# A change to a kernel

A Trainium2 kernel in Tile. Each change is traced through the code before it is run; then its result is given, and at the end why.

## The inputs

From the reference program:

~~~python
D_MODEL = 1024
BATCH = 1
SEQ = 256
DEPTH = 2
CHUNK = 64
Q_BLOCK = 128
HEAD_DIM = 64
ATTN_HEADS = D_MODEL // 128
CONV_GROUPS = D_MODEL // 256
HGRN_HEADS = D_MODEL // 256
CONV_WIDTH = 3
ATTN_W = ATTN_HEADS * HEAD_DIM
CONV_C = CONV_GROUPS * HEAD_DIM
HGRN_W = HGRN_HEADS * HEAD_DIM
D_MIX = ATTN_W + CONV_C + HGRN_W
IN_SIZES = (ATTN_W, ATTN_W, ATTN_W, ATTN_HEADS,
            CONV_C, CONV_C, CONV_C,
            HGRN_W, HGRN_W, HGRN_W, HGRN_W)
D_IN = sum(IN_SIZES)
IN_SPLITS = [int(v) for v in np.cumsum(IN_SIZES)[:-1]]
D_FF = (7 * D_MODEL) // 2
N_EXPERTS = 8
TOP_K = 2
N_DENSE = (DEPTH + 1) // 2
N_MOE = DEPTH // 2
EPS = 1e-6
FORGET_BIAS_MEAN = 3.0
MASK_VALUE = -1e30
MASK_LOG_DECAY = -1e4
TINY = 1e-30
kernel_name = "hybrid_fox_shortconv_hgrn2_moe"
_drawn_inputs = setup_inputs
def setup_inputs(seed: int = 0) -> dict:
    key = jax.random.key(seed)
    ks = jax.random.split(key, 24)
    f32 = jnp.float32
    nrm = lambda k, shape, s: jax.random.normal(k, shape, f32) * s
    return {
        "x": nrm(ks[0], (BATCH, SEQ, D_MODEL), 1.0),
        "norm_mix": 1.0 + nrm(ks[1], (DEPTH, D_MODEL), 0.02),
        "w_in": nrm(ks[2], (DEPTH, D_MODEL, D_IN), D_MODEL ** -0.5),
        "attn_f_bias": FORGET_BIAS_MEAN + nrm(ks[3], (DEPTH, ATTN_HEADS), 0.1),
        "q_norm_gain": 1.0 + nrm(ks[4], (DEPTH, HEAD_DIM), 0.02),
        "k_norm_gain": 1.0 + nrm(ks[5], (DEPTH, HEAD_DIM), 0.02),
        "conv_w": nrm(ks[6], (DEPTH, CONV_WIDTH, CONV_C), CONV_WIDTH ** -0.5),
        "hgrn_lb_logits": nrm(ks[7], (DEPTH, HGRN_W), 0.1),
        "mix_out_gain": 1.0 + nrm(ks[8], (DEPTH, D_MIX), 0.02),
        "w_out": nrm(ks[9], (DEPTH, D_MIX, D_MODEL), D_MIX ** -0.5),
        "norm_ffn": 1.0 + nrm(ks[10], (DEPTH, D_MODEL), 0.02),
        "ffn_w_gate": nrm(ks[11], (N_DENSE, D_MODEL, D_FF), D_MODEL ** -0.5),
        "ffn_w_up": nrm(ks[12], (N_DENSE, D_MODEL, D_FF), D_MODEL ** -0.5),
        "ffn_w_down": nrm(ks[13], (N_DENSE, D_FF, D_MODEL), D_FF ** -0.5),
        "moe_router_w": nrm(ks[14], (N_MOE, D_MODEL, N_EXPERTS), D_MODEL ** -0.5),
        "moe_router_b": nrm(ks[15], (N_MOE, N_EXPERTS), 0.01),
        "moe_w_gate": nrm(ks[16], (N_MOE, N_EXPERTS, D_MODEL, D_FF), D_MODEL ** -0.5),
        "moe_w_up": nrm(ks[17], (N_MOE, N_EXPERTS, D_MODEL, D_FF), D_MODEL ** -0.5),
        "moe_w_down": nrm(ks[18], (N_MOE, N_EXPERTS, D_FF, D_MODEL), D_FF ** -0.5),
    }
def setup_inputs(seed=0):
    import zlib
    import numpy as np
    out = dict(_drawn_inputs(seed))
    spreads = {}
    factors = {'hgrn_lb_logits': 7.13, 'moe_router_b': 14.768, 'k_norm_gain': 2.909}
    for name, (base, spread) in spreads.items():
        noise = np.random.default_rng([zlib.crc32(name.encode()), seed]).standard_normal(out[name].shape)
        drawn = base * np.exp(spread * noise) if base else spread * noise
        out[name] = __import__('jax').numpy.asarray(drawn.astype(out[name].dtype))
    for name, factor in factors.items():
        out[name] = (out[name] * factor).astype(out[name].dtype)
    return out
~~~

## The kernel

This version passes the check below. Parts that the changes do not touch are left out, as marked.

~~~python
from contextlib import ExitStack
import concourse.bass as bass
import concourse.tile as tile
from concourse import mybir
F32 = mybir.dt.float32
F32R = mybir.dt.float32r
BF16 = mybir.dt.bfloat16
I32 = mybir.dt.int32
U32 = mybir.dt.uint32
AF = mybir.ActivationFunctionType
ALU = mybir.AluOpType
AX = mybir.AxisListType
PSUM = bass.MemoryType.PSUM
P = 128
D = 1024
T = 256
KT = D // P
DFF = 3584
# ... lines 19 to 28 stand in the diff
SM_GQ = 48
SM_GK = 50
SM_CONV = 52
SM_LB = 64
SM_RB = 68
SM_FB = 76
SM_WF = 78
SM_WR = 206
# ... lines 37 to 58 stand in the diff
                    return
            buf = self.free.pop(0)
            _, a, b = x.shape
            v = buf[0]()[:, :a * b].rearrange("p (a b) -> p a b", a=a)
            n = a // 2 if fine else a
            for j in range(0, a, n):
# ... lines 65 to 100 stand in the diff
        self.banks = self.banks_pool.__enter__()
        self.st = Stream(self.nc, self.raw, parts)
        self.bg = []
    stage = "all"
    TAGS = dict(z=3, lv=2, S=3)
    MOE_TAGS = dict(z=2, lv=2, ls=2, S=2)
    def block(self, i, dt=F32):
        return self.blocks.tile([P, 2048], dt, name=f"b{i}")
    def bank(self, tag="S"):
        return self.banks.tile([P, 512], F32, name=tag, bufs=self.tags[tag])
    def bank2(self, tag="S"):
        return self.bank(tag).rearrange("p (j t) -> p j t", j=2)
    def tick(self, n=1):
        for _ in range(n):
            if self.bg:
                self.bg.pop(0)()
    def load_x(self):
        nc = self.nc
        self.xT = self.res.tile([P, KT, T], F32, name="xT")
# ... lines 120 to 122 left out
        parts = [lambda a=a, b=b: nc.sync.dma_start(self.xT[:, a:b], xv[:, a:b]) for a, b in ((0, 2), (2, 4), (4, 8))]
        parts.pop(0)()
        self.st.between = parts
    def constants(self, scr, itb):
        nc, c, m = self.nc, self.const, self.mconst
        scr, itb = scr.bitcast(I32), itb.bitcast(I32).rearrange("p (k a b) -> p k a b", k=KT, a=2)
# ... lines 129 to 136 stand in the diff
        self.ident = c.tile([P, P], F32, name="ident")
        nc.vector.tensor_scalar(self.ident, jp, 0.0, None, ALU.is_equal)
        def later():
            self.identb = m.tile([P, P], BF16, name="identb")
            nc.vector.tensor_scalar(self.identb, jp, 0.0, None, ALU.is_equal)
            self.causal = m.tile([P, P], BF16, name="causal")
            nc.vector.tensor_scalar(self.causal, jp, 0.0, -1e30, ALU.is_gt, ALU.mult)
            self.before = c.tile([P, P], BF16, name="before")
# ... lines 145 to 147 left out
            nc.gpsimd.iota(it, pattern=[[-2, KT], [1, 16]], base=0, channel_multiplier=0)
            self.E = m.tile([P, KT, 16], F32, name="E")
            nc.vector.tensor_scalar(self.E[0:64], it[0:64], 0.0, 1.0 / 64, ALU.is_equal, ALU.mult)
            nc.vector.tensor_scalar(self.E[64:P], it[64:P], 1.0, 1.0 / 64, ALU.is_equal, ALU.mult)
            nc.gpsimd.iota(itb, pattern=[[2, KT], [1, 2], [0, 64]], base=0, channel_multiplier=-1)
            self.B = m.tile([48, KT, P], F32R, name="B")
# ... lines 154 to 184 left out
            for w in (1, 2, 4, 8, 16, 32, 64):
                n = 64 // w
                mk = m.tile([P, 64], F32, name=f"lm{w}")
                nc.gpsimd.affine_select(mk, onesf, pattern=[[-2 * w, n], [0, w]], compare_op=ALU.is_ge,
                                        fill=0.0, base=0, channel_multiplier=1)
                nc.gpsimd.affine_select(mk, mk, pattern=[[2 * w, n], [0, w]], compare_op=ALU.is_gt,
                                        fill=0.0, base=w, channel_multiplier=-1)
# ... lines 192 to 219 left out
    def split_x(self, col, k, hk):
        nc = self.nc
        hi = hk.tile([P, T], F32R, name="hi")
        lo = hk.tile([P, T], F32R, name="lo")
# ... lines 224 to 231 left out
    def token_scale(self, tmp, out):
# ... lines 233 to 241 left out
        ms = self.bank("lv")
        nc.tensor.matmul(ms[:, :T], self.ones, s[:, 0], start=True, stop=True)
        R = out.tile([P, T], F32, name="R", bufs=1)
# ... lines 245 to 251 left out
    def chunk(self, c, h, banks, ticks=1):
        def part(p, bank):
            wh, wl = self.st.get(c, p)
            for n, (o, cols, *tok) in enumerate(bank):
                for i in range(2):
                    hi, lo = h[2 * p + i]
                    f, e = p + i + n == 0, p == 3 and i == 1
                    if tok:
                        ts, = tok
                        ops = ((hi[:, ts], wh[:, i, cols]), (hi[:, ts], wl[:, i, cols]), (lo[:, ts], wh[:, i, cols]))
                    else:
                        ops = ((wh[:, i, cols], hi), (wh[:, i, cols], lo), (wl[:, i, cols], hi))
                    for m, (a, b) in enumerate(ops):
                        self.mm(o, a, b, f and m == 0, e and m == 2)
# ... lines 266 to 269 left out
        for bank in banks:
# ... lines 271 to 273 left out
    def chunk_t(self, c, h, tiles=4, ticks=1):
# ... lines 275 to 278 left out
    def mm(self, out, lhsT, rhs, start, stop):
        self.nc.tensor.matmul(out, lhsT, rhs, start=start, stop=stop, skip_group_check=True)
    def head_scale(self, a, pool, by=None):
# ... lines 282 to 291 left out
    def plan_mixer(self, l):
# ... lines 293 to 296 left out
        plan = {n: self.st.add(w[:, 0:4, a:b], w[:, 4:8, a:b], fine=(l == 0 and n == "rqf"))
# ... lines 298 to 301 left out
    def mixer(self, l, plan, h, hk, next_col):
        nc, tc = self.nc, self.tc
        with ExitStack() as ctx:
# ... lines 305 to 307 left out
            sml = ctx.enter_context(tc.tile_pool(name="mx_sml", bufs=4))
            return self.mixer_body(l, plan, h, hk, next_col, ta, tl, to, sml)
    def mixer_body(self, l, plan, h, hk, next_col, ta, tl, to, sml):
        nc = self.nc
        tmp = lambda: ta.tile([P, 2, T], F32, name="t2")
        wide = lambda a: a[:, None, :].to_broadcast([P, 2, T])
        flat = lambda a: a.rearrange("p c t -> p (c t)")
        even_odd = (slice(0, 64), slice(64, P))
        toks = (slice(0, P), slice(P, T))
        part = lambda b, i, n: b[:, i * T:(i + n) * T].rearrange("p (c t) -> p c t", c=n)
# ... lines 318 to 328 left out
        R = rt = R2 = None
# ... lines 330 to 340 left out
        zi, zg = self.bank2("z"), self.bank2("z")
# ... lines 342 to 344 left out
        sq, sg = tmp(), tmp()
# ... lines 346 to 403 left out
        mv = [to.tile([P, 2, 2, 2, 64], F32, name="on") for _ in range(2)]
        for t in mv:
            nc.gpsimd.memset(t, 0.0)
        def level(m):
# ... lines 408 to 435 left out
            for u in range(2):
                Av = A[:, u].rearrange("p g (n u m) -> p g n u m", u=2, m=m)[:, :, :, 1]
                mk = self.lmask[m].bitcast(U32).rearrange("p (n m) -> p n m", m=m)
                pv = pl[:, :, u].rearrange("p g (n m) -> p g n m", m=m)
                if m == 1:
                    Av, mk, pv = Av[:, :, :, 0], mk[:, :, 0], pv[:, :, :, 0]
                elif m == 64:
                    Av, mk, pv = Av[:, :, 0], mk[:, 0], pv[:, :, 0]
# ... lines 444 to 459 left out
        def out_norm(k, y):
            s = to.tile([P, 2, T], F32, name="on")
            nc.scalar.activation(s, y, AF.Square)
            ms = self.bank("lv")[:16, :T]
# ... lines 464 to 471 left out
            yn = to.tile([P, 2, T], F32, name="on")
            for j in range(2):
                g = self.sm[:, SM_GOUT + 8 * l + k + j:SM_GOUT + 8 * l + k + j + 1]
                nc.vector.scalar_tensor_tensor(yn[:, j], y[:, j], g, pb[:, j], ALU.mult, ALU.mult)
                hi = hk.tile([P, T], F32R, name="hi")
                lo = hk.tile([P, T], F32R, name="lo")
# ... lines 478 to 488 left out
        ms = self.bank()[:16, :T]
# ... lines 490 to 510 left out
        S = {}
# ... lines 512 to 547 left out
        def over(i):
# ... lines 549 to 561 left out
        nc.vector.tensor_tensor(cx, z[0], wide(R2), ALU.mult)
        nc.vector.tensor_tensor(cb, z[1], wide(R), ALU.mult)
        zc, = self.chunk_t(plan["cc"], h, 2, 2)
# ... lines 565 to 574 left out
        self.tick(len(self.bg))
        out_norm(4, yc)
        over(2)
        out_norm(2, ya[:, 2:4])
# ... lines 579 to 585 stand in the diff
    def project(self, z, c, x, first, last):
        def part(r, b):
            wh, wl = self.st.get(c, r)
            hi, lo = x[r]
            for j in (2 * b, 2 * b + 1):
                o, s = z[b][:, j % 2], slice(j * P, (j + 1) * P)
                self.mm(o, wh[:, 0, s], hi, first and r == 0 and j % 2 == 0, False)
                self.mm(o, wh[:, 0, s], lo, False, False)
                self.mm(o, wl[:, 0, s], hi, False, last and r == 3)
        for rs in ((0,), (1,), (2, 3)) if last else ((0,), (1,), (2,), (3,)):
            for b in range(4):
                for r in rs:
                    part(r, b)
    def residual_bank(self, z, b):
        k = slice(2 * b, 2 * b + 2)
# ... lines 601 to 622 left out
    def ffn(self, plan, h, hk, next_col):
        nc, tc = self.nc, self.tc
        g, u, dn = plan
        with ExitStack() as ctx:
            sml = ctx.enter_context(tc.tile_pool(name="ff_sml", bufs=1))
            tp = ctx.enter_context(tc.tile_pool(name="ff_tmp", bufs=4))
            R = None
            def up(b):
                nonlocal R
                zg = self.chunk_t(g[b], h)
                if b == 0:
                    s = self.block(0).rearrange("p (n c t) -> p n c t", n=4, c=2)
                    s = [s[:, n] for n in range(4)]
                    R, _ = self.token_scale(lambda: s.pop(0), sml)
# ... lines 637 to 644 left out
                zu = self.chunk_t(u[b], h)
                out = []
                for i in range(2):
# ... lines 648 to 650 left out
                    al = tp.tile([P, 2, T], F32R, name="al")
                    nc.scalar.activation(ah, a, AF.Copy)
                    nc.vector.tensor_tensor(al, a, ah.bitcast(F32), ALU.subtract)
                    out += [(ah[:, j], al[:, j]) for j in range(2)]
                return out
            y = []
            def down(b, a):
                if b == 0:
                    y.extend(self.bank2(t) for t in ("S", "S", "S", "lv"))
                self.project(y, dn[b], a, b == 0, b == NB - 1)
            prev = up(0)
            for b in range(NB):
                nxt = up(b + 1) if b + 1 < NB else None
                down(b, prev)
                prev = nxt
            return self.residual(y, next_col, hk)
    def plan_moe(self, j):
        d = self.d
        more = [(r, b) for r in range(NBIG) for b in range(NB)]
# ... lines 670 to 678 stand in the diff
        self.expert = {}
        def half(w, r, i, n, c):
            def view(e):
                x = w[j].rearrange("e (k p) c -> e p k c", p=P)[e, :, i:i + n, c]
                return x if r == 0 else x.rearrange("e p k c -> (e p) k c")
            if r == 0:
                return view(0)
# ... lines 686 to 697 stand in the diff
        blocks, steps, plan = plan
        with ExitStack() as ctx:
            big = ctx.enter_context(tc.tile_pool(name="me_big", bufs=1))
            xps = [ctx.enter_context(tc.tile_pool(name=f"me_x{i}", bufs=1)) for i in range(5)]
            yp = ctx.enter_context(tc.tile_pool(name="me_y", bufs=1))
            xbuf = lambda i: xps[i].tile([P, 2, KT, P], F32R, name=f"x{i}")
# ... lines 704 to 710 stand in the diff
            rgates = big.tile([P, 2, NE, 2], F32, name="rgates")
            slot = big.tile([P, 2, NE], F32, name="slot")
            rslot = big.tile([P, 2, NE], F32, name="rslot")
            room = big.tile([P, NE], F32, name="room")
            order = big.tile([P, NE], I32, name="order")
            over = big.tile([P, 1], I32, name="over")
# ... lines 717 to 736 stand in the diff
                for j in range(2):
                    for t in range(2):
                        self.mm(pg[:, j * T:(j + 1) * T], (hth, htl)[n][:, t, (k + j) * P:(k + j + 1) * P], rhs(t),
                                t == 0, t == 1)
                return pg
            def back(Sm, i, r):
                pt = self.bank()
                for t in range(2):
                    nc.tensor.transpose(pt[:, t * P:(t + 1) * P], Sm[:, t, i].bitcast(F32), self.ident)
                for t in range(2):
                    self.mm(pt[:, 2 * P:2 * P + 2], Sm[:, t, i].bitcast(F32), rgates[:, t, r], t == 0, t == 1)
                sT = tp.tile([P, T], F32R, name="sT", bufs=4)
                gs = tp.tile([P, 2], F32, name="gs", bufs=4)
                nc.scalar.activation(sT, pt[:, 0:2 * P], AF.Copy)
                nc.vector.tensor_copy(gs, pt[:, 2 * P:2 * P + 2])
# ... lines 752 to 762 stand in the diff
                        else:
                            nc.vector.tensor_copy(dst, pv[:, :, i])
# ... lines 765 to 771 stand in the diff
                    pv = pv.rearrange("p (j a b) -> p a j b", j=2, a=4)
                    for m in range(2):
                        nc.scalar.activation(pair[m][:, :, k:k + 2, n * 64:(n + 1) * 64], pv[:, 2 * m:2 * m + 2],
                                             AF.Copy)
                return [lambda k=k, n=n: step(k, n) for k in range(0, KT, 2) for n in range(2)]
            order_of = {getattr(mybir.EngineType, n) for n in ("PE", "Activation", "DVE")}
# ... lines 778 to 784 stand in the diff
                low(1, 0)
                for step in first[0:2]:
                    step()
                low(0, 1)
# ... lines 789 to 797 stand in the diff
            for r in range(1, NE):
                self.expert[r] = nc.values_load(order[0:1, r:r + 1], engines=[mybir.EngineType.SP], min_val=0,
                                                max_val=NE - 1)
            tp = ctx.enter_context(tc.tile_pool(name="me_tmp", bufs=1))
            def up_piece(z, n, r, b, h):
                wh, wl = self.st.get(plan[n, r, b], h)
                ks = (2 * h, 2 * h + 1)
                if r < NBIG:
                    ops = [(xs[r][:, i, k], w, k) for i, w in ((0, wh), (1, wh), (0, wl)) for k in ks]
                else:
                    ops = [(xs[r][:, k], w, k) for w in (wh, wl) for k in ks]
# ... lines 809 to 815 stand in the diff
                if r < NBIG:
                    nc.vector.scalar_tensor_tensor(a[0], z, sTs[r][1][:, 1:2], a[0], ALU.mult, ALU.mult)
                else:
                    a.append(tp.tile([P, 512], F32, name="au"))
                    nc.scalar.activation(a[1], z, AF.Copy, scale=sTs[r][1][:, 1:2])
            def turn(r, a, extra=None):
                pt = self.bank()
                if r < NBIG:
                    for q in range(4):
                        nc.tensor.transpose(pt[:, q * P:(q + 1) * P], a[0][:, q * P:(q + 1) * P], self.ident)
                    ah, al = (tp.tile([P, 4, P], F32R, name=n) for n in ("ah", "al"))
                    pv = pt.rearrange("p (r s) -> p r s", r=4)
                    nc.scalar.activation(ah, pv, AF.Copy)
                    nc.vector.tensor_tensor(al, pv, ah.bitcast(F32), ALU.subtract)
                    return ah, al
                pv = pt.rearrange("p (m r s) -> p m r s", m=2, r=4)
# ... lines 832 to 838 stand in the diff
                nc.scalar.activation(x[:, :, 0:64], ac, AF.Copy)
                nc.vector.tensor_tensor(x[:, :, 64:P], ac, x[:, :, 0:64].bitcast(F32), ALU.subtract)
                return x,
            def down_piece(r, b, a, q):
                if b == 0 and q == 0:
                    ys[r] = [self.bank(t) for t in (("lv", "lv") if r < NBIG else ("ls", "ls"))]
                wh, wl = self.st.get(plan["d", r, b], q)
                f, z = b == 0 and q == 0, b == NB - 1 and q == 3
                ops = ((a[0], wh), (a[1], wh), (a[0], wl)) if r < NBIG else ((a[0], wh), (a[0], wl))
                n = len(ops)
                for c, i in ([(c, i) for c in range(2) for i in range(n)] if z else
                             [(c, i) for i in range(n) for c in range(2)]):
                    x, w = ops[i]
                    self.mm(ys[r][c], x[:, q], w[:, 0, c * 512:(c + 1) * 512], f and i == 0, z and i == n - 1)
            def finish(r):
                sT, gs = sTs.pop(r)
                y = ys.pop(r)
# ... lines 856 to 860 left out
                def add(k):
                    pg = self.bank()
                    for j in range(2):
                        s = slice((k + j) % 4 * P, ((k + j) % 4 + 1) * P)
                        for i in range(2):
                            self.mm(pg[:, j * T:(j + 1) * T], y2[:, i, k // 4, s], sT, i == 0, i == 1)
                    nc.vector.tensor_tensor(self.xT[:, k:k + 2], self.xT[:, k:k + 2],
                                            pg.rearrange("p (j t) -> p j t", j=2), ALU.add)
                    if r == NE - 1:
                        self.store(k, 2)
                return [lambda k=k: add(k) for k in range(0, KT, 2)]
            due = {}
            done = 0
            def after(n, *fns):
                for j, fn in enumerate(fns):
                    due.setdefault(done + n + j, []).append(fn)
            def piece(fn, *args):
                nonlocal done
                fn(*args)
                done += 1
                for fn in due.pop(done, []):
                    fn()
            self.st.limit = None
# ... lines 884 to 923 stand in the diff
                        adds = finish(r)
                        if r < NE - 1:
                            after(3, *adds)
                        else:
                            for add in adds:
                                add()
                    if (r, b) == (0, 4):
                        select(rslot, 0, 1)
# ... lines 932 to 939 stand in the diff
        plT = rp.tile([NE, T], F32, name="plT")
        wr = self.sm[:, SM_WR:SM_WR + 64].rearrange("p (k e) -> p k e", e=NE)
        toks = (slice(0, P), slice(P, T))
        pl, ms = self.bank("lv")[:NE, :T], self.bank("lv")[:, 0:2]
        def logits(b):
            for k in (2 * b, 2 * b + 1):
                self.mm(pl, wr[:, k], h[:, k], k == 0, k == KT - 1)
        hp = {}
        def turn(t, g):
            hp[t, g] = self.bank("z" if (t, g) != (1, 1) else "S")
            for k in range(4):
                nc.tensor.transpose(hp[t, g][:, k * P:(k + 1) * P], h[:, 4 * g + k, toks[t]], self.ident)
        sq = ybuf().bitcast(F32).rearrange("p a b (j t) -> p (a b) j t", j=2)
        sq = [sq[:, b] for b in range(4)]
        def scaled(k):
            g = self.sm[:, SM_GFFN + 8 * l + k:SM_GFFN + 8 * l + k + 1]
            if k % 2:
                nc.scalar.activation(h[:, k], self.xT[:, k], AF.Copy, scale=g)
            else:
                nc.vector.tensor_scalar(h[:, k], self.xT[:, k], g, None, ALU.mult)
        def square(b):
            nc.scalar.activation(sq[b], self.xT[:, 2 * b:2 * b + 2], AF.Square)
        def add(b):
            nc.vector.tensor_tensor(sq[0], sq[0], sq[b], ALU.add)
# ... lines 964 to 970 left out
                    scaled(2 * c)
                    scaled(2 * c + 1)
                    logits(c)
# ... lines 974 to 982 stand in the diff
            nc.tensor.transpose(pl[:, t], plT[:, toks[t]], self.ident[:NE, :NE])
        for t, g in ((0, 0), (1, 0), (0, 1)):
            turn(t, g)
        rt = rp.tile([P, 2], F32, name="rt")
        self.rstd(ms, rt, rp.tile([P, 2], F32, name="rtt"))
        def high(t, g):
            s = slice(g * 512, (g + 1) * 512)
            nc.scalar.activation(hth[:, t, s], hp[t, g], AF.Copy)
        for t, g in ((0, 0), (1, 0), (0, 1)):
            high(t, g)
        def low(t, g):
            s = slice(g * 512, (g + 1) * 512)
            nc.vector.tensor_tensor(htl[:, t, s], hp[t, g], hth[:, t, s].bitcast(F32), ALU.subtract)
        lg = rp.tile([P, 2, NE], F32, name="lg")
        top = rp.tile([P, 2, 8], F32, name="top")
        idx = rp.tile([P, 2, 8], U32, name="idx")
# ... lines 999 to 1005 left out
        w = rp.tile([P, 2, 2], F32, name="w")
        nc.vector.tensor_tensor(w[:, :, 1], top[:, :, 1], top[:, :, 0], ALU.subtract)
        nc.scalar.activation(w[:, :, 1], w[:, :, 1], AF.Exp)
        xf = rp.tile([P, 2, 2], F32, name="xf")
        nc.vector.tensor_scalar(xf, idx[:, :, 0:2], 1.0, None, ALU.add)
        e01 = [rp.tile([P, 2, NE], F32, name=f"e{i}") for i in range(2)]
        for i in range(2):
            nc.vector.tensor_tensor(e01[i], iot[:, None, 0:NE].to_broadcast([P, 2, NE]),
                                    xf[:, :, i:i + 1].to_broadcast([P, 2, NE]), ALU.is_equal)
        selb = rp.tile([P, 2, NE], BF16, name="selb")
        nc.vector.tensor_tensor(selb, e01[0], e01[1], ALU.add)
        sel = rp.tile([P, 2, NE], F32, name="sel")
        nc.vector.tensor_tensor(sel, e01[0], e01[1], ALU.add)
        pp = self.bank("lv")
        self.mm(pp[:, 0:8], self.before, selb[:, 0], True, True)
        self.mm(pp[:, 8:16], self.onesb, selb[:, 0], True, False)
# ... lines 1022 to 1027 stand in the diff
        nc.vector.scalar_tensor_tensor(slot, pp[:, 0:16].rearrange("p (t e) -> p t e", t=2), 1.0, sel, ALU.add,
                                       ALU.mult)
# ... lines 1030 to 1036 stand in the diff
                                    key[:, :, None].to_broadcast([P, NE, NE]), ALU.is_ge)
            rank = rp.tile([P, NE], F32, name="rank")
            nc.vector.tensor_reduce(rank, sq8, AX.X, ALU.add)
            perm = rp.tile([P, NE, NE], F32, name="perm")
            nc.vector.tensor_tensor(perm, ids[:, :, None].to_broadcast([P, NE, NE]),
                                    rank[:, None, :].to_broadcast([P, NE, NE]), ALU.is_equal)
            nc.vector.tensor_tensor(sq8, perm, ids[:, None, :].to_broadcast([P, NE, NE]), ALU.mult)
            nc.vector.tensor_reduce(key, sq8, AX.X, ALU.add)
            nc.vector.tensor_scalar(order, key, -1.0, None, ALU.add)
            by = rp.tile([P, 2, NE, NE], F32, name="by")
            def by_rank(out, a):
                nc.vector.tensor_tensor(by, perm[:, None].to_broadcast([P, 2, NE, NE]),
                                        a[:, :, None, :].to_broadcast([P, 2, NE, NE]), ALU.mult)
                nc.vector.tensor_reduce(out, by, AX.X, ALU.add)
            by_rank(rslot, slot)
# ... lines 1052 to 1054 left out
            for i in range(2):
                nc.vector.tensor_tensor(e01[i], e01[i], w[:, :, i:i + 1].to_broadcast([P, 2, NE]), ALU.mult)
            nc.vector.tensor_tensor(gates, e01[0], e01[1], ALU.add)
            by_rank(rgates[:, :, :, 0], gates)
# ... lines 1059 to 1065 stand in the diff
        return low, rest
    def overflow(self, xb, wb, tp, ybuf, S, slot, room, gates, rgates, over, hth, htl, iot):
        nc, d = self.nc, self.d
        n = nc.values_load(over[0:1, 0:1], min_val=0, max_val=T)
        with self.tc.If(n > 0):
            xb, wb, yb = (t.bitcast(F32).rearrange("p a k c -> p (a k c)") for t in (xb, wb, ybuf()))
            a = xb[:, 1536:2048]
            x = xb[:, 0:D].rearrange("p (k c) -> p k c", k=KT)
            n_w = 0
            def weights(w, n):
                nonlocal n_w
                for i in range(0, n, n // 2):
                    v = wb[:, n_w % 2 * D:(n_w % 2 + 1) * D].rearrange("p (a b) -> p a b", a=n // 2)
# ... lines 1079 to 1083 left out
            S = Sr.bitcast(F32)
# ... lines 1085 to 1087 left out
            for e in range(NE):
# ... lines 1089 to 1105 left out
                for b in range(NB):
                    c = slice(b * 512, (b + 1) * 512)
                    zz = []
                    for nm in ("gate", "up"):
                        w = d["moe_w_" + nm][0, e].rearrange("(k p) c -> p k c", p=P)[:, :, c]
                        zz.append(self.bank("z"))
                        for q in range(0, KT, 4):
                            for k, v in weights(w[:, q:q + 4], 4):
                                self.mm(zz[-1], x[:, q + k], v, q + k == 0, q + k == KT - 1)
                    nc.scalar.activation(a, zz[0], AF.Silu, scale=gs[:, 1:2])
                    nc.vector.scalar_tensor_tensor(a, zz[1], gs[:, 1:2], a, ALU.mult, ALU.mult)
                    pa = self.bank()
                    for r in range(4):
                        nc.tensor.transpose(pa[:, r * P:(r + 1) * P], a[:, r * P:(r + 1) * P], self.ident)
                    aT = tp.tile([P, 4, P], F32, name="ah")
                    nc.vector.tensor_copy(aT, pa.rearrange("p (r s) -> p r s", r=4))
                    w = d["moe_w_down"][0, e, c].rearrange("(r p) c -> p r c", p=P)
                    for q in range(0, 4, 2):
                        for r, v in weights(w[:, q:q + 2], 2):
                            for i in range(2):
                                self.mm(y[i], aT[:, q + r], v[:, i * 512:(i + 1) * 512], b + q + r == 0,
                                        b == NB - 1 and q + r == 3)
                for i in range(2):
                    nc.vector.tensor_scalar(yb[:, i * 512:(i + 1) * 512], y[i], gs[:, 0:1], None, ALU.mult)
                for k in range(KT):
# ... lines 1131 to 1136 stand in the diff
    def run(self):
        self.load_x()
        pm0 = self.plan_mixer(0)
        pf0 = self.plan_ffn(0)
        pm1 = self.plan_mixer(1)
        pe1 = self.plan_moe(0)
        self.st.load()
        with self.tc.tile_pool(name="mconst", bufs=1) as self.mconst, self.tc.tile_pool(name="hk", bufs=10) as hk:
            h = [self.split_x(SM_GMIX, k, hk) for k in range(KT)]
# ... lines 1146 to 1195 left out
~~~

## The check

Each version is built for the chip and then run in the instruction-level simulator with its race detector on. The run must end, and the outputs must be finite and agree with the reference within bounds. A version can fail by a data race, a semaphore race, a deadlock, NaN or inf, wrong values, a read of memory that it has not written, or a refusal by the build. The simulator fills memory that was never written with NaN and refuses most reads of bytes that still belong to an earlier tile. Tile gives a tile its slot at its first write; tiles of one tag take their slots in the order in which the code first writes them, while other ready work may be reordered; a deadlock over slots is found when the kernel is built. The race detector takes semaphore waits and drains, with what follows from them, as order. Queue order serves between TensorE's matmuls and transposes, except in the row-tile case below; on another engine it does not order a compute instruction's write after an earlier compute instruction's read, whatever the distance. It also counts as data races, when nothing orders them, two engines on one PSUM bank and 32-partition quadrant, reads included; two matmuls from different row tiles of one tiling mode into one bank and quadrant; and two Pool instructions in which different Q7 cores both read or both write the same 16 partitions, the cores being counted from each operand's start partition. A wait on an engine's compute instruction covers its earlier compute instructions. Most reads of SBUF or PSUM bytes last written under another tensor's name are refused, padding included.

## Change 1, to the kernel above

~~~diff
--- before.py
+++ after.py
@@ -19,10 +19,11 @@
 NB = DFF // 512
 NE = 8
 EPS = 1e-6
-NBIG = 4
+NBIG = 3
 LEAD = 3
-RAW_BUFS = 4
-PART_BUFS = 3
+RAW_BUFS = 3
+HI_BUFS = 4
+LO_BUFS = 3
 SM_GMIX = 0
 SM_GFFN = 16
 SM_GOUT = 32
@@ -37,22 +38,21 @@
 SM_N = 270
 class Stream:
     def __init__(self, nc, raw, parts):
-        self.nc = nc
+        self.nc, self.parts = nc, parts
         self.free = [(lambda: raw.tile([P, 2048], F32, name="raw"), None)] * RAW_BUFS
-        self.parts = parts
         self.limit = None
-        self.src, self.raw, self.split = [], {}, {}
-        self.n_load = self.n_split = 0
+        self.src, self.raw, self.hi, self.lo = [], {}, {}, {}
+        self.n_load = self.n_hi = self.n_lo = 0
         self.between = []
-    def add(self, *halves, fine=False):
-        self.src += [(x, fine) for x in halves]
+    def add(self, *halves, fine=False, wide=False):
+        self.src += [(x, fine, wide) for x in halves]
         return len(self.src) // 2 - 1
     def more(self, raw, until=None):
         self.free.append((raw, until))
         self.load()
     def load(self):
         while self.free and self.n_load < len(self.src):
-            x, fine = self.src[self.n_load]
+            x, fine, _ = self.src[self.n_load]
             if callable(x):
                 x = x()
                 if x is None:
@@ -65,36 +65,55 @@
                 self.nc.sync.dma_start(v[:, j:j + n], x[:, j:j + n])
                 if self.between:
                     self.between.pop(0)()
-            self.raw[self.n_load] = v, buf, n
+            self.raw[self.n_load] = v, buf
             self.n_load += 1
-    def fill(self):
+    def part(self, n, parts, name):
+        i, h = divmod(n, 2)
+        v, wide = self.raw[i][0], self.src[i][2]
+        a, b = v.shape[1:]
+        if not h:
+            parts[i] = self.parts.tile([P, 2048], F32R, name=name, bufs=dict(whi=HI_BUFS, wlo=LO_BUFS)[name])
+            parts[i] = parts[i][:, :a * b].rearrange("p (a b) -> p a b", a=a)
+        elif wide:
+            return None, None
+        s = slice(0, a) if wide else slice(h * a // 2, (h + 1) * a // 2)
+        return v[:, s], parts[i][:, s]
+    def high(self):
         self.load()
-        v, buf, n = self.raw[self.n_split]
-        a, b = v.shape[1:]
-        hi, lo = (self.parts.tile([P, 2048], F32R, name=m)[:, :a * b].rearrange("p (a b) -> p a b", a=a)
-                  for m in ("whi", "wlo"))
-        for j in range(0, a, n):
-            s = slice(j, j + n)
-            self.nc.scalar.activation(hi[:, s], v[:, s], AF.Copy)
-            self.nc.vector.tensor_tensor(lo[:, s], v[:, s], hi[:, s].bitcast(F32), ALU.subtract)
-        self.split[self.n_split] = (hi, lo)
-        self.n_split += 1
-        if buf[1] is None or self.n_load + len(self.free) + 1 <= buf[1]:
-            self.free.append(buf)
+        x, hi = self.part(self.n_hi, self.hi, "whi")
+        self.n_hi += 1
+        if hi is not None:
+            self.nc.scalar.activation(hi, x, AF.Copy)
+    def low(self):
+        if self.n_hi == self.n_lo:
+            self.high()
+        i, h = divmod(self.n_lo, 2)
+        x, lo = self.part(self.n_lo, self.lo, "wlo")
+        self.n_lo += 1
+        if lo is not None:
+            a = lo.shape[1]
+            self.nc.vector.tensor_tensor(lo, x, self.hi[i][:, h * a:(h + 1) * a].bitcast(F32), ALU.subtract)
+        if h:
+            buf = self.raw.pop(i)[1]
+            if buf[1] is None or self.n_load + len(self.free) < buf[1]:
+                self.free.append(buf)
     def get(self, c, h):
         i, q = 2 * c + h // 2, h % 2
-        while self.n_split < min(i + PART_BUFS - 1 + q, self.limit or len(self.src)):
-            self.fill()
-        hi, lo = self.split[i]
-        n = hi.shape[1] // 2
-        return hi[:, q * n:(q + 1) * n], lo[:, q * n:(q + 1) * n]
+        n = 2 * i + q + 2 * LO_BUFS - 1
+        last = self.limit or 2 * len(self.src)
+        while self.n_lo < min(n, last):
+            self.low()
+        while self.n_hi < min(n + 2 * (HI_BUFS - LO_BUFS), last):
+            self.high()
+        n = self.hi[i].shape[1] // 2
+        return self.hi[i][:, q * n:(q + 1) * n], self.lo[i][:, q * n:(q + 1) * n]
 class Kern:
     def __init__(self, tc, ctx, d):
         self.tc, self.nc, self.d = tc, tc.nc, d
         self.const = ctx.enter_context(tc.tile_pool(name="const", bufs=1))
         self.res = ctx.enter_context(tc.tile_pool(name="res", bufs=1))
         self.raw = ctx.enter_context(tc.tile_pool(name="rawp", bufs=RAW_BUFS))
-        parts = ctx.enter_context(tc.tile_pool(name="parts", bufs=PART_BUFS))
+        parts = ctx.enter_context(tc.tile_pool(name="parts", bufs=1))
         self.blocks = ctx.enter_context(tc.tile_pool(name="blocks", bufs=1))
         self.tags = self.TAGS
         self.banks_pool = tc.tile_pool(name="banks", bufs=1, space=PSUM)
@@ -129,8 +148,10 @@
         jp, it, ith = scr[:, 0:P], scr[:, P:2 * P].rearrange("p (k c) -> p k c", k=KT), scr[:104, 256:264]
         onesf = scr.bitcast(F32)[:, 264:328]
         lbt = scr.bitcast(F32)[:, 328:344]
-        self.ones = c.tile([P, P], F32, name="ones")
+        self.ones = m.tile([P, P], F32, name="ones")
         nc.vector.memset(self.ones, 1.0 / D)
+        self.ones1 = c.tile([P, 1], F32, name="ones1")
+        nc.vector.memset(self.ones1, 1.0 / D)
         self.eps = c.tile([P, 1], F32, name="eps")
         nc.vector.memset(self.eps, EPS)
         nc.gpsimd.iota(jp, pattern=[[1, P]], base=0, channel_multiplier=-1)
@@ -579,7 +600,7 @@
         over(3)
         z = [self.bank2(t) for t in ("z", "z", "z", "S")]
         if next_col is None:
-            self.st.limit = 2 * plan["o"][1][0] + 2
+            self.st.limit = 4 * plan["o"][1][0] + 4
         for c, ks in plan["o"]:
             self.project(z, c, [yh[k] for k in ks], ks[0] == 6, ks[0] != 6)
         return z if next_col is None else self.residual(z, next_col, hk)
@@ -670,9 +691,10 @@
         less = [(r, b) for r in range(NBIG, NE) for b in range(NB)]
         blocks, more = more[:LEAD], more[LEAD:]
         for i, x in enumerate(less):
-            blocks += [x] + more[i:i + 1]
+            at = [min(k * len(more) // (len(less) - 2), len(more)) for k in (i, i + 1)]
+            blocks += [x] + more[at[0]:at[1]]
         n = len(blocks)
-        steps = [("u", 0)] + [s for i in range(1, n) for s in (("u", i), ("d", i - 1))] + [("d", n - 1)]
+        steps = [(k, i - j) for i in range(n + 2) for j, k in enumerate("gud") if 0 <= i - j < n]
         steps.remove(("d", n - 3))
         steps.insert(-2, ("d", n - 3))
         plan = {}
@@ -686,12 +708,13 @@
             return lambda: view(bass.ds(self.expert[r], 1)) if r in self.expert else None
         for kind, i in steps:
             r, b = blocks[i]
-            if kind == "u":
-                for m, w in (("g", d["moe_w_gate"]), ("u", d["moe_w_up"])):
-                    plan[m, r, b] = self.st.add(*(half(w, r, q, 4, slice(b * 512, (b + 1) * 512)) for q in (0, 4)))
+            if kind != "d":
+                w = d["moe_w_gate" if kind == "g" else "moe_w_up"]
+                halves = (half(w, r, q, 4, slice(b * 512, (b + 1) * 512)) for q in (0, 4))
             else:
-                plan["d", r, b] = self.st.add(*(half(d["moe_w_down"], r, 4 * b + q, 2, slice(0, D)) for q in (0, 2)),
-                                              fine=(i == n - 1))
+                halves = (half(d["moe_w_down"], r, 4 * b + q, 2, slice(0, D)) for q in (0, 2))
+            plan[kind, r, b] = self.st.add(*halves, fine=(kind, i) == ("d", n - 1),
+                                           wide=(kind, i) not in (("g", 0), ("d", n - 1)))
         return blocks, steps, plan
     def moe(self, l, plan, z):
         nc, tc = self.nc, self.tc
@@ -704,7 +727,7 @@
             ybuf = lambda: yp.tile([P, 2, 2, 512], F32R, name="y")
             spare = lambda t: t.rearrange("p a k c -> p (a k c)").bitcast(F32)
             self.st.more(lambda: spare(xbuf(3)), 2 * plan["d", 0, 4] + 2)
-            self.st.more(lambda: spare(xbuf(4)), 2 * plan["g", 1, 0])
+            self.st.more(lambda: spare(xbuf(4)), 2 * plan["d", 1, 3] + 2)
             hth = big.tile([P, 2, D], F32R, name="hth")
             htl = big.tile([P, 2, D], F32R, name="htl")
             gates = big.tile([P, 2, NE], F32, name="gates")
@@ -717,20 +740,19 @@
             iot = big.tile([P, P], F32, name="iot")
             nc.gpsimd.iota(iot, pattern=[[1, P]], base=1, channel_multiplier=0,
                            allow_small_or_imprecise_dtypes=True)
-            iot2 = big.tile([P, 2, 64], F32, name="iot2")
-            nc.gpsimd.iota(iot2, pattern=[[0, 2], [1, 64]], base=1, channel_multiplier=0,
-                           allow_small_or_imprecise_dtypes=True)
-            iot2 = iot2.rearrange("p a b -> p (a b)")
+            iot2 = iot[:, None, 0:64].to_broadcast([P, 2, 64])
             both = big.tile([P, 64], F32, name="both")
             nc.vector.tensor_tensor(both, self.ident[:, 0:64], self.ident[:, 64:P], ALU.add)
             S = big.tile([P, 2, 2, P], F32R, name="S")
-            S2 = big.tile([P, 2, NE - NBIG, P], F32R, name="S2")
+            S2 = big.tile([P, 2, NE - 1 - NBIG, P], F32R, name="S2")
             def select(where, i, r):
                 for t in range(2):
                     nc.vector.tensor_scalar(S[:, t, i], iot, where[:, t, r:r + 1], None, ALU.is_equal)
             def select2(r):
                 for t in range(2):
-                    nc.vector.tensor_scalar(S2[:, t, r - NBIG], iot2, rslot[:, t, r:r + 1], None, ALU.is_equal)
+                    out = S2[:, t, r - NBIG] if r < NE - 1 else S[:, t, 1]
+                    nc.vector.tensor_scalar(out.rearrange("p (a b) -> p a b", a=2), iot2, rslot[:, t, r:r + 1], None,
+                                            ALU.is_equal)
             sTs, xs, acts, ys = {}, {}, {}, {}
             def rows(k, n, rhs):
                 pg = self.bank()
@@ -752,11 +774,14 @@
                 sTs[r] = (sT, gs)
             def gather(ranks):
                 for r, x in ranks:
-                    xs[r] = xbuf(x)
+                    xs[r] = xbuf(x) if r < NBIG else xbuf(x)[:, 0]
                 def step(k, n):
                     pv = rows(k, n, lambda t: S[:, t].rearrange("p a b -> p (a b)"))
                     pv = pv.rearrange("p (j a b) -> p j a b", j=2, a=2)
                     for i, (r, _) in enumerate(ranks):
+                        if r >= NBIG:
+                            nc.scalar.activation(xs[r][:, k:k + 2, n * 64:(n + 1) * 64], pv[:, :, i, 0:64], AF.Copy)
+                            continue
                         dst = xs[r][:, n, k:k + 2]
                         if r > 0 or n == 0:
                             nc.scalar.activation(dst, pv[:, :, i], AF.Copy)
@@ -765,7 +790,7 @@
                 return [lambda k=k, n=n: step(k, n) for k in range(0, KT, 2) for n in range(2)]
             def gather2():
                 pair = [xbuf(1), xbuf(2)]
-                for r in range(NBIG, NE):
+                for r in range(NBIG, NE - 1):
                     xs[r] = pair[(r - NBIG) // 2][:, (r - NBIG) % 2]
                 def step(k, n):
                     pv = rows(k, n, lambda t: S2[:, t, :, 0:64])
@@ -778,7 +803,7 @@
             ctx.enter_context(tc.manual_schedule(engines=order_of))
             with tc.tile_pool(name="me_route", bufs=1) as rp:
                 low, rest = self.route(l, z, rp, ybuf, hth, htl, gates, rgates, slot, rslot, room, order, over, iot)
-                self.st.more(lambda: spare(ybuf()), 2 * plan["d", 0, NB - 1] + 2)
+                self.st.more(lambda: spare(ybuf()), 2 * min(plan["d", r, NB - 1] for r in range(NE)) + 2)
                 select(slot, 0, 0)
                 select(slot, 1, 1)
                 first = gather([(0, 0)])
@@ -789,9 +814,8 @@
                 low(1, 1)
                 for step in first[2:4]:
                     step()
-                self.st.fill()
+                self.st.low()
                 rest()
-                self.st.fill()
             self.banks_pool.__exit__(None, None, None)
             self.tags = self.MOE_TAGS
             self.banks = ctx.enter_context(tc.tile_pool(name="mbanks", bufs=1, space=PSUM))
@@ -809,7 +833,7 @@
                 for m, (x, w, k) in enumerate(ops):
                     self.mm(z, x, w[:, k - 2 * h], h == 0 and m == 0, h == 3 and m == len(ops) - 1)
             def gate(r, z):
-                a = tp.tile([P, 512], F32, name="a")
+                a = tp.tile([P, 512], F32, name="a", bufs=2)
                 nc.scalar.activation(a, z, AF.Silu if r < NBIG else AF.Copy, scale=sTs[r][1][:, 1:2])
                 return [a]
             def up_done(r, z, a):
@@ -832,7 +856,7 @@
                 for m in range(2):
                     for q in range(4):
                         self.mm(pv[:, m, q], a[m][:, q * P:(q + 1) * P], both, True, True)
-                ac = tp.tile([P, 4, 64], F32, name="ac")
+                ac = tp.tile([P, 4, 64], F32, name="al")
                 nc.scalar.activation(ac, pv[:, 0], AF.Silu)
                 nc.vector.tensor_tensor(ac, ac, pv[:, 1], ALU.mult)
                 x = tp.tile([P, 4, P], F32R, name="ah") if extra is None else xbuf(extra)[:, 0, 0:4]
@@ -884,40 +908,38 @@
             for j, fns in enumerate((first[4:6], first[6:8], [lambda: back(S, 0, 0)])):
                 due[j + 1] = fns
             def selects2():
-                for r in range(NBIG, NE):
+                for r in range(NBIG, NE - 1):
                     select2(r)
             after(4, selects2, *gather2())
             n = len(blocks)
             turned = {}
             for kind, i in steps:
                 r, b = blocks[i]
-                if kind == "u":
-                    if i and blocks[i - 1] == (1, 0):
-                        self.overflow(xbuf(4), xbuf(0), tp, ybuf, S, slot, room, gates, rgates, over, hth, htl, iot)
-                    if r >= NBIG and b == 0:
-                        after(1, lambda r=r: back(S2, r - NBIG, r))
-                    if r in (2, 3) and b == 0:
-                        after(1, lambda r=r: back(S, r - 2, r))
-                    zg, zu = self.bank("z"), self.bank("z")
-                    def gate_done(r=r, i=i, zg=zg):
-                        acts[i] = gate(r, zg)
-                    def both_done(r=r, i=i, zu=zu):
-                        up_done(r, zu, acts[i])
+                if kind != "d":
+                    if kind == "g" and b == 0 and r >= NBIG:
+                        after(1, lambda r=r: back(*((S2, r - NBIG) if r < NE - 1 else (S, 1)), r))
+                    if kind == "g" and b == 0 and r == 2:
+                        after(1, lambda: back(S, 0, 2))
+                    z = self.bank("z")
+                    def done_with(kind=kind, i=i, r=r, z=z):
+                        if kind == "g":
+                            acts[i] = gate(r, z)
+                        else:
+                            up_done(r, z, acts[i])
                     for h in range(4):
-                        piece(up_piece, zg, "g", r, b, h)
-                    if i:
-                        turned[i - 1] = turn(blocks[i - 1][0], acts.pop(i - 1), 3 if i == n - 1 else None)
-                    after(1, gate_done)
-                    for h in range(4):
-                        piece(up_piece, zu, "u", r, b, h)
-                    if i < n - 1:
-                        after(1, both_done)
+                        piece(up_piece, z, kind, r, b, h)
+                        if kind == "g" and h == 0 and i > 1:
+                            turned[i - 2] = turn(blocks[i - 2][0], acts.pop(i - 2))
+                        if (kind, i, h) == ("u", n - 1, 2):
+                            turned[n - 2] = turn(blocks[n - 2][0], acts.pop(n - 2), 3)
+                    if i < n - 1 or kind == "g":
+                        after(1, done_with)
                     else:
-                        both_done()
+                        done_with()
                 else:
                     for q in range(4):
                         piece(down_piece, r, b, turned[i], q)
-                        if (i, q) == (n - 3, 2):
+                        if i == n - 3 and q == 2:
                             turned[n - 1] = turn(blocks[n - 1][0], acts.pop(n - 1), 4)
                     del turned[i]
                     if b == NB - 1:
@@ -932,8 +954,9 @@
                         after(1, *gather([(1, 3)]), lambda: back(S, 0, 1))
                     if (r, b) == (1, 3):
                         select(rslot, 0, 2)
-                        select(rslot, 1, 3)
-                        after(1, *gather([(2, 4), (3, 0)]))
+                        select2(NE - 1)
+                        after(1, *gather([(2, 4), (NE - 1, 0)]))
+            self.overflow(xbuf(4), xbuf(0), tp, ybuf, S, slot, room, gates, rgates, over, hth, htl, iot)
     def route(self, l, z, rp, ybuf, hth, htl, gates, rgates, slot, rslot, room, order, over, iot):
         nc = self.nc
         h = rp.tile([P, KT, T], F32, name="h32")
@@ -974,9 +997,9 @@
         add(2)
         add(3)
         nc.vector.tensor_tensor(sq[0][:, 0], sq[0][:, 0], sq[0][:, 1], ALU.add)
-        self.st.fill()
+        self.st.low()
         for t in range(2):
-            self.mm(ms[:, t:t + 1], sq[0][:, 0, toks[t]], self.ones[:, 0:1], t == 0, True)
+            self.mm(ms[:, t:t + 1], sq[0][:, 0, toks[t]], self.ones1, t == 0, True)
         nc.scalar.activation(plT, pl, AF.Copy)
         pl = self.bank("lv")[:, 0:2 * NE].rearrange("p (t e) -> p t e", t=2)
         for t in range(2):
@@ -1022,6 +1045,8 @@
         self.mm(pp[:, 8:16], self.before, selb[:, 1], False, True)
         for t in range(2):
             self.mm(pp[:, 16:24], self.onesb, selb[:, t], t == 0, t == 1)
+        counts = rp.tile([P, NE], F32, name="counts")
+        nc.scalar.activation(counts, pp[:, 16:24], AF.Copy)
         turn(1, 1)
         high(1, 1)
         low(0, 0)
@@ -1030,7 +1055,7 @@
         def rest():
             ids = iot[:, 0:NE]
             key = rp.tile([P, NE], F32, name="key")
-            nc.vector.scalar_tensor_tensor(key, pp[:, 16:24], 8.0, ids, ALU.mult, ALU.subtract)
+            nc.vector.scalar_tensor_tensor(key, counts, 8.0, ids, ALU.mult, ALU.subtract)
             nc.vector.tensor_scalar(key[:, 0:1], key[:, 0:1], 8.0 * (T + 1), None, ALU.add)
             sq8 = rp.tile([P, NE, NE], F32, name="sq8")
             nc.vector.tensor_tensor(sq8, key[:, None, :].to_broadcast([P, NE, NE]),
@@ -1059,7 +1084,7 @@
             nc.vector.tensor_copy(rgates[:, :, :, 1], rt[:, :, None].to_broadcast([P, 2, NE]))
             nc.vector.tensor_scalar(room, rank, NBIG + 0.5, 64.0, ALU.is_lt, ALU.mult)
             nc.vector.tensor_scalar(room, room, 64.0, None, ALU.add)
-            nc.vector.tensor_tensor(key, room, pp[:, 16:24], ALU.subtract)
+            nc.vector.tensor_tensor(key, room, counts, ALU.subtract)
             mn = rp.tile([P, 1], F32, name="mn")
             nc.vector.tensor_reduce(mn, key, AX.X, ALU.min)
             nc.vector.tensor_scalar(over, mn, -1.0, 0.0, ALU.mult, ALU.max)
@@ -1131,6 +1156,8 @@
                     pg = self.bank()[:, :T]
                     self.mm(pg, yb[:, k * P:(k + 1) * P], sT, True, True)
                     nc.vector.tensor_tensor(self.xT[:, k], self.xT[:, k], pg, ALU.add)
+            for k in range(0, KT, 4):
+                self.store(k, 4)
     def store(self, k, n):
         ov = self.d["out"].rearrange("(k p) t -> p k t", p=P)
         self.nc.sync.dma_start(ov[:, k:k + n], self.xT[:, k:k + n])
~~~

### Trace

1. Hunks, in order.
 - Constants: NBIG 4→3, RAW_BUFS 4→3, HI_BUFS 4, LO_BUFS 3.
 - Stream: `fill` becomes `high` (ACT, tag whi) and `low` (DVE, tag wlo), counted in halves, with a `wide` flag; `get` and the raw release are rewritten.
 - Kern: the parts pool takes bufs per tag. `ones` moves to mconst; `ones1` is new.
 - Mixer end: `limit` counts halves.
 - plan_moe: new interleave of `less` and `more`; steps g, u, d staggered by one block each.
 - moe: new until-values; `iot2` a broadcast; S2 has 4 ranks; rank 7 is selected in S[:, :, 1] and gathered into xbuf(0).
 - Temporaries: `a` has 2 slots; `ac` takes the tag `al`.
 - Main loop rewritten; overflow runs last and stores again.
 - route: `ones1` for the sum, `counts` in place of the PSUM read.

2. Stream counts. `get(0,0)` asks n_lo ≥ min(0+0+6-1, last)=5 and n_hi ≥ 7. Half 5 is the second half of entry 2, so LO covers entries 0..2: 3 wlo slots. Hi halves 0..6 cover entries 0..3: 4 whi slots. `get(0,1)` gives 6 and 8, the same entries. At i=1, q=0, n_lo=7 starts entry 3, after the last use of entry 0 was issued. The counts fit. With `wide`, `part` returns the full slice at h=0 and `None, None` at h=1; in `low`, h=0 then, so `self.hi[i][:, 0:a]` is the whole tile. The second half is skipped after `parts[i]` exists. Closed by `elif wide: return None, None`, which stands after the `if not h` branch.

3. Raw release. `low` pops `self.raw[i]` at h=1. Does `high` read `raw[i]` later? `if self.n_hi == self.n_lo: self.high()` keeps hi at or ahead of lo, so no.

4. Space. Parts plus raw were 4+2·3=10 tiles of 8 KiB and are 3+4+3=10. S2 shrinks by a rank, `iot2` goes, `ac` goes, one `a` of 2 KiB comes. Growth is small; no sum is needed.

5. `ones1` is written by `nc.vector.memset(self.ones1, 1.0 / D)` under its own name before route reads it as a [P,1] moving operand. `counts` is written on ACT from `pp[:, 16:24]` after the matmuls and read later in `rest` by DVE. Both are legal: PSUM read by ACT, then SBUF by DVE.

6. Ranks. `rank` counts from 1, so `NBIG + 0.5 = 3.5` gives 128 places to three experts, matching `r < NBIG`. S2 holds ranks 3..6 (4×64=256 columns), filling `rows`' moving width T. Rank 7 sits in S[:, :, 1]; `back(S, 1, 7)` matches `(S, 1)`.

7. Block list, by number. `more` has 21 entries, 3 lead, 18 remain; `less` has 5·7=35. `at` is k·18//33, capped at 18. i=0 gives [0,0]: nothing. i=1 gives [0,1]: one. i=32 gives [576//33=17, 18]: more[17], which is (2,6). i=33 and 34 give nothing. less[32] is (7,4), less[33]=(7,5), less[34]=(7,6). So n=56, blocks[52]=(7,4), blocks[53]=(2,6), blocks[54]=(7,5), blocks[55]=(7,6). Block n-3 is a big one. In the former list the 25 spare big blocks ran out after less[24] of 28, so the last blocks were all small.

8. Steps. The tail made by the comprehension is g55, u54, d53, u55, d54, d55. Removing d53 and inserting at -2 gives g55, u54, u55, d53, d54, d55.

9. Slots on a middle trip: g(i), u(i-1), d(i-2). `turn(i-2)` comes after g(i)'s first piece; up_done for i-2 fell due with that same piece, before the turn, as `piece` runs `due.pop(done)` before returning. `a` holds i-2 and i-1, and block i's is written after the turn of i-2: 2 slots suffice. `ah` and `al` of i-3 were last read in d(i-3), before g(i). No clash there.

10. The tail, with the tag `al`. At g55, h=0, `turned[53]` is made by the big path: `ah, al = (tp.tile([P, 4, P], F32R, name=n) for n in ("ah", "al"))`, in a pool of bufs=1. Both stay live until d53, where `ops = ((a[0], wh), (a[1], wh), (a[0], wl))` reads al for q=0..3.
 At u55, h=2, `turned[n - 2] = turn(blocks[n - 2][0], acts.pop(n - 2), 3)` runs for (7,5). The extra buffer xbuf(3) spares `ah`. But the small path now does `ac = tp.tile([P, 4, 64], F32, name="al")` and its first write is `nc.scalar.activation(ac, pv[:, 0], AF.Silu)`. With one slot, this ACT instruction must wait until al of block 53 is released, after d53's q=3 matmuls. Is that only a stall?

11. Following ACT: after u55's fourth piece, `done_with()` runs at once for ("u", 55), and `nc.scalar.activation(a[1], z, AF.Copy, ...)` writes `au` of block 55, later on ACT than ac of 54.
 Following PE: d53 q=0, 1, 2, then `if i == n - 3 and q == 2: turned[n - 1] = turn(blocks[n - 1][0], acts.pop(n - 1), 4)`. Its matmuls `self.mm(pv[:, m, q], a[m][...], both, True, True)` with m=1 read au of 55. Only afterwards is d53 q=3 issued.
 The chain: ac(54) waits for d53 q=3; au(55) is behind ac(54) on ACT; turn(55) waits for au(55); d53 q=3 is behind turn(55) on PE. That is a cycle.

12. Could reordering break it? `ctx.enter_context(tc.manual_schedule(engines=order_of))` names PE, Activation and DVE and is still open in the loop, so ACT and PE keep the code's order. With that order kept, neither engine can step past the blocked instruction. Before the change `ac` had a tag of its own and the cycle had no first edge.

13. Remaining places. At d53's end `finish(2)` sets its four adds 3 to 6 pieces ahead, inside the eight left. Overflow now follows `finish(7)` and adds to xT after the first stores, then stores again; xT is a tile, so its accesses are tracked. Whether the two stores to `out` are ordered depends on Tile's tracking of DRAM and stays open. The hidden overflow lines are not judged.

14. Weighing. The slot cycle on `al` lies in unconditional code, independent of the data, and is found while the kernel is built, before the second stores could matter. The forecast is a deadlock over the single `al` slot at blocks 53, 54 and 55.

Verdict before the run: it deadlocks (chance of passing: 5 in 100).

### Result

The version deadlocked.

~~~text
DeadlockException: Deadlock detected!
Tile al_12936 (needed by I-12937, InstActivation from kernel.py::860) is waiting for a slot of tag 'al' (without tag= or offset=, a tile's tag is its name) of pool 'me_tmp' (bufs=1); all of that tag's slots are held by al_12850.
If the tiles on a line above must be live at the same time, raise bufs= for their tag or give some of them another tag.
  line 1219, in kernel: with tile.TileContext(nc) as tc:
~~~

## Trying a fix

Steps 10 and 11 found this. Line 860 is the Silu into `ac`, so `al_12936` is the `ac` of block 54, and `al_12850` is the `al` of block 53. A repair can free `ac` from that slot. The finished `au` tile supplies room without new space.

~~~diff
--- before.py
+++ after.py
@@ -857,5 +857,5 @@
                     for q in range(4):
                         self.mm(pv[:, m, q], a[m][:, q * P:(q + 1) * P], both, True, True)
-                ac = tp.tile([P, 4, 64], F32, name="al")
+                ac = a[1][:, 0:256].rearrange("p (q s) -> p q s", q=4)
                 nc.scalar.activation(ac, pv[:, 0], AF.Silu)
                 nc.vector.tensor_tensor(ac, ac, pv[:, 1], ALU.mult)
~~~

The Silu now waits only for the turn's own matmuls, already issued on PE, so `au` of block 55 gets its slot before the next turn. The first 256 columns of `au` are overwritten only after all eight matmuls, since Tile tracks that dependence, and every read of `ac` precedes the next `au`. Space stays unchanged. The remaining risk lies in the overflow's second store, the space total and hidden lines. Chance of passing: 77 in 100.

The patched version passed the check.

The run confirms the build and every checked output in simulation; the patched version was not run on a chip. The patch cures the fault: `ac` no longer asks for `al`, and the change's block order and second `a` slot stay. It gives up a separate buffer, so `au` is held until the subtraction in `turn` has read `ac`. No run tested the other hunks alone. No other printed place shows the slip.

## Why change 1 failed

The rule that decides it: a tag with bufs=1 has one slot, and Tile hands it over only when the earlier tile's last reader is done. The message states the slot count. A wait of this kind is harmless unless that reader is queued behind, or itself needs, work that depends on the waiting write or on something queued after it. Before the change `ac` had its own tag, and block n - 3 was a small one, which takes no `al`.

On a chip. The build stops while the instructions are being ordered, so no program exists and nothing reaches a chip.

The trace in hindsight. The forecast was right. Steps 7, 8, 10 and 11 decided it, and their numbers recount correctly.

Step 2 counts half 5 as made by `get(0,0)`, but n_lo ≥ 5 makes halves 0..4, ending with the first half of entry 2; the entries are still 0..2, so its slot count holds. Step 4, "S2 shrinks by a rank", is false: `NE - NBIG` was 8 - 4 = 4 and `NE - 1 - NBIG` is 8 - 1 - 3 = 4. Step 9, "fell due with that same piece", is false on a middle trip: u(i-2) is followed by d(i-3), whose q=0 piece runs `up_done`; only at i=2 does g(i)'s first piece do so. The order before the turn still holds.

Step 12 assumed what `manual_schedule` does; the message fits it. Step 13's doubt about the second stores also applies to the patched version, which met no fault in simulation. Its left-out overflow lines stayed unjudged.

To carry over. When a temporary takes over another tag's single slot, or the order of blocks around a shared slot changes, list the tail's steps by number and check that the slot's last reader does not sit, in queue order, behind work that needs the waiting write or anything queued after it.
